# A change to a kernel

A Trainium2 kernel in raw Bass. Each change is traced through the code before it is run; then its result is given, and at the end why.

## The inputs

From the reference program:

~~~python
D_MODEL = 1024
BATCH = 1
SEQ = 512
DEPTH = 1
DEC_BATCH = 8
DEC_SEQ = 8
PAST_LEN = 2048
PAGE_SIZE = 128
R_HEAD_DIM = 64
R_HEADS = D_MODEL // (2 * R_HEAD_DIM)
R_WIDTH = R_HEADS * R_HEAD_DIM
DECAY_LORA = 64
AAA_LORA = 64
GATE_LORA = 128
LNX_EPS = 64e-5
F_HEAD_DIM = 64
F_HEADS = D_MODEL // (2 * F_HEAD_DIM)
F_WIDTH = F_HEADS * F_HEAD_DIM
Q_BLOCK = 128
N_EXPERTS = 64
TOP_K = 6
N_GROUPS = 8
TOPK_GROUPS = 4
EXPERT_FF = 256
SHARED_FF = 256
ROUTED_SCALE = 2.5
NORM_EPS = 1e-6
OFF_R = 0
OFF_K = OFF_R + R_WIDTH
OFF_V = OFF_K + R_WIDTH
OFF_WLO = OFF_V + R_WIDTH
OFF_ALO = OFF_WLO + DECAY_LORA
OFF_GLO = OFF_ALO + AAA_LORA
R_COLS = OFF_GLO + GATE_LORA
OFF_FQ = R_COLS
OFF_FK = OFF_FQ + F_WIDTH
OFF_FV = OFF_FK + F_WIDTH
OFF_FF = OFF_FV + F_WIDTH
OFF_GR = OFF_FF + F_HEADS
OFF_GF = OFF_GR + D_MODEL
IN_COLS = OFF_GF + D_MODEL
kernel_name = 'rwkv7_fox_moe_adaln_step'
F32 = jnp.float32
~~~

The reference program's inputs, by name, type and shape:

~~~text
x_prompt: float32 [1, 512, 1024]
x_sample: float32 [8, 8, 1024]
c_prompt: float32 [1, 1024]
c_sample: float32 [8, 1024]
cache_k: float32 [160, 128, 8, 64]
cache_v: float32 [160, 128, 8, 64]
cache_logf: float32 [160, 128, 8]
page_table: int32 [8, 16]
state_wkv: float32 [8, 8, 64, 64]
state_shift: float32 [8, 1024]
w_ada: float32 [1024, 6144]
b_ada: float32 [6144]
norm1_g: float32 [1024]
w_in: float32 [1024, 5384]
mu_shift: float32 [1792]
w0: float32 [512]
w_w2: float32 [64, 512]
a0: float32 [512]
w_a2: float32 [64, 512]
w_g2: float32 [128, 512]
k_k: float32 [512]
k_a: float32 [512]
r_k: float32 [8, 64]
lnx_w: float32 [512]
lnx_b: float32 [512]
b_f: float32 [8]
w_br_r: float32 [512, 1024]
w_br_f: float32 [512, 1024]
w_out: float32 [1024, 1024]
norm2_g: float32 [1024]
w_router: float32 [1024, 64]
e_bias: float32 [64]
w_exp_gate: float32 [64, 1024, 256]
w_exp_up: float32 [64, 1024, 256]
w_exp_down: float32 [64, 256, 1024]
w_sh_gate: float32 [1024, 256]
w_sh_up: float32 [1024, 256]
w_sh_down: float32 [256, 1024]
normf_g: float32 [1024]
~~~

## The kernel

This version passes the check below. Parts that the changes do not touch are left out, as marked.

~~~python
from contextlib import ExitStack
import numpy as np
import concourse.bass as bass
from concourse import mybir
ALU = mybir.AluOpType
ACT = mybir.ActivationFunctionType
AX = mybir.AxisListType
F32 = mybir.dt.float32
I32 = mybir.dt.int32
U32 = mybir.dt.uint32
D = 1024
DC = D // 128
NP_ = 512
NB = 8
NS = 8
NSM = NB * NS
NT = NP_ + NSM
NTP = NP_ // 128
NTT = NTP + 1
H = 8
HD = 64
W = H * HD
NPAIR = H // 2
# ... lines 24 to 26 left out
NCOL = NT + NB
# ... lines 28 to 50 left out
def tile_rows(i):
    return 128 if i < NTP else NSM
def build(nc, t, o):
    ctx = ExitStack()
    with ctx:
        ARENA = 53156
        arena = ctx.enter_context(nc.sbuf_tensor("arena", [128, ARENA], F32))
        psum = ctx.enter_context(nc.psum_tensor("psum", [128, 8, 512], F32))
        def view(off, *dims):
            n = int(np.prod(dims))
            assert off + n <= ARENA, (off, dims)
            a = arena[:, off:off + n]
            if len(dims) == 2:
                a = a.rearrange("p (a b) -> p a b", a=dims[0])
            elif len(dims) == 3:
                a = a.rearrange("p (a b c) -> p a b c", a=dims[0], b=dims[1])
            return a
# ... lines 68 to 74 left out
        def scratch(name, shape, dt=F32):
            return nc.dram_tensor(name, shape, dt).ap()
        ident, ones = take(128), take(128)
# ... lines 78 to 94 left out
        e_mid, e_end = take(NPAIR, NTP), take(NPAIR, NTP)
# ... lines 96 to 100 left out
        CONST = at[0]
# ... lines 102 to 105 left out
        hT = take(DC, NCOL)
        PM = take(RCH, NT)
        qT, kT, vtok = take(NPAIR, NT), take(NPAIR, NT), take(NTT, W)
        ring0 = at[0]
        wring = [take(DC, 512) for _ in range(3)]
        wdown = view(ring0 + 5632, DC, 320)
        small0 = at[0]
        KK, AA, LW, CC, GG, BV = [take(NPAIR, NT) for _ in range(6)]
# ... lines 114 to 117 left out
        PM0 = CONST + DC * NCOL
# ... lines 119 to 126 left out
        sstate = view(small0 + 4 * 2304 + 1300, D)[0:NB]
        slot2 = ring0 + 2 * DC * 512
        fT = view(slot2 + 2600, NT)
        ktok = view(slot2, NTT, W)
        lftok = view(slot2 + 2560, NTT, H)
        lora_wa, lora_g = view(small0 + 5 * 2304, W), view(small0 + 5 * 2304 + W, W)
        exp_neg = [view(slot2 + 600 * k, NT) for k in range(2)]
        rows_l = [view(slot2 + 1200 + 512 * k, 512) for k in range(2)]
# ... lines 135 to 149 stand in the diff
        Pb, PTb = [view(small0 + 5 * 2304 + 512 * k, 512) for k in range(2)], [view(small0 + 5 * 2304 + 1024 + 512 * k, 512) for k in range(2)]
        lf_pages, rev = view(small0 + 4 * 2304, PG, H), view(small0 + 4 * 2304 + 1024, H, PG)
        yfT = CC
        vpage = [view(ring0 + 2048 * k, 4, W) for k in range(5)]
        kpage = [view(PM0, 4, W), view(PM0 + 2048, 4, W), view(ring0 + 5 * 2048, 4, W)]
        KTb = [view(PM0 + 4096 + 512 * k, 512) for k in range(6)]
        Ssb = [view(at_q, PAST + 64) for at_q in (QKV0, small0)]
        revT = view(small0 + PAST + 64, PAST)[0:64]
# ... lines 158 to 251 left out
        ada_rows = sem("ada_rows")
# ... lines 253 to 257 left out
        v_ps, v_out, f_act, lf_done = sem("v_ps"), sem("v_out"), sem("f_act"), sem("lf_done")
# ... lines 259 to 265 left out
        rk_in, rk_ps, t1_ready, e_ready, prep_done = sem("rk_in"), sem("rk_ps"), sem("t1_ready"), sem("e_ready"), sem("prep_done")
        kv_stored = sem("kv_stored")
        tm_ps, tm_out, at_ps, at_out = sem("tm_ps"), sem("tm_out"), sem("at_ps"), sem("at_out")
        ml_done, p_ps, p_out, dt_ps, t_add = sem("ml_done"), sem("p_ps"), sem("p_out"), sem("dt_ps"), sem("t_add")
        s0_ready, r_ps, r_out, u_ps, u_out = sem("s0_ready"), sem("r_ps"), sem("r_out"), sem("u_ps"), sem("u_out")
        y_ps, y_out, s_ps, s_out = sem("y_ps"), sem("y_out"), sem("s_ps"), sem("s_out")
        st_ps, st_out = sem("st_ps"), sem("st_out")
        ro_ps, ro_out = sem("ro_ps"), sem("ro_out")
        x_ready, x_ps, x_out, w_ps, w_out_ = sem("x_ready"), sem("x_ps"), sem("x_out"), sem("w_ps"), sem("w_out_")
# ... lines 275 to 299 left out
        def levels(i):
            return 7 if i < NTP else 3
        def lv(i, m, g):
            return 14 * i + 2 * m + g + 1
        def lvp(i, m, g):
            return 12 * i + 2 * (m - 1) + g + 1
# ... lines 306 to 312 left out
        def _(sp):
            def load(dst, src, s):
                sp.dma_start(dst, src).then_inc(s, 16)
            def store(dst, src, s=out_sem):
                sp.dma_start(dst, src).then_inc(s, 16)
# ... lines 318 to 320 left out
            def weights(n):
# ... lines 322 to 326 left out
                if kind == "ada":
                    src = t['w_ada'].rearrange("(p c) n -> p c n", c=DC)[:, :, 512 * j:512 * j + 512]
                elif kind == "in":
                    a, b = in_cols[j]
                    slot = slot[:, :, 0:b - a]
                    src = t['w_in'].rearrange("(p c) n -> p c n", c=DC)[:, :, a:b]
                elif kind == "gate":
                    src = t['w_in'].rearrange("(p c) n -> p c n", c=DC)[:, :, j:j + 512]
                elif kind == "out":
                    src = t['w_out'].rearrange("(c p) n -> p c n", p=128)[:, :, 512 * j:512 * j + 512]
                elif kind == "shared":
                    slot = slot.rearrange("p c n -> p (c n)")
                    load(slot[:, 0:2048].rearrange("p (c n) -> p c n", c=DC), t['w_sh_gate'].rearrange("(p c) n -> p c n", c=DC), landed)
                    slot, src = slot[:, 2048:4096].rearrange("p (c n) -> p c n", c=DC), t['w_sh_up'].rearrange("(p c) n -> p c n", c=DC)
                elif kind == "down":
                    slot = wdown.rearrange("p c n -> p (c n)")
                    load(slot[:, 2048:2560].rearrange("p (c n) -> p c n", c=DC), t['w_router'].rearrange("(p c) n -> p c n", c=DC), landed)
                    slot, src = slot[:, 0:2048].rearrange("p (c n) -> p c n", c=2), t['w_sh_down'].rearrange("(p c) n -> p c n", c=2)
# ... lines 345 to 367 left out
            for i in range(NTT):
# ... lines 369 to 374 left out
                store(vd, vtok[0:r, i, :], kv_stored)
                sp.wait_ge(lf_out, i + 1)
                store(kd, ktok[0:r, i, :], kv_stored)
                store(ld, lftok[0:r, i, :], kv_stored)
# ... lines 379 to 384 stand in the diff
                if j + 2 < 12:
                    weights(8 + j + 2)
                    ada_bias(j + 2)
                sp.wait_ge(ada_rows, j - 3)
# ... lines 389 to 395 stand in the diff
                         t['state_wkv'][b, 2 * p:2 * p + 2].rearrange("h i j -> i h j"), lora_landed)
            sp.wait_ge(w_out_, 1)
            store(o['wkv_prompt'][0].rearrange("h i j -> i h j"), prompt_state.rearrange("i (h j) -> i h j", h=H))
            for p in range(NPAIR):
                for half in range(2):
                    sp.wait_ge(w_out_, 2 + 2 * p + half)
# ... lines 402 to 407 stand in the diff
                number = [sp.value_load(table[:, NPG * b + 4 * g + k:NPG * b + 4 * g + k + 1], min_val=0, max_val=159) for k in range(4)]
                if q >= 3:
                    sp.wait_ge(kt_tr, 4 * (q - 3) + 4)
                for k in range(4):
                    load(kpage[q % 3][:, k:k + 1, :], t['cache_k'].rearrange("n s h d -> n s (h d)")[bass.ds(number[k], 1)]
# ... lines 413 to 462 left out
            def load_down(e, u):
                src = t['w_exp_down'][bass.ds(e, 1)]
# ... lines 465 to 510 left out
        def _(pool):
            params = [(mu_c, 'mu_shift'), (w0c, 'w0'), (a0c, 'a0'), (kkc, 'k_k'), (kac, 'k_a'), (rkc, 'r_k'),
                      (lwc, 'lnx_w'), (lbc, 'lnx_b')]
            for dst, name in params:
                src = t[name] if name != 'r_k' else t[name].rearrange("h d -> (h d)")
                pool.dma_start(dst, src.rearrange("(c p) -> p c", p=128)).then_inc(par_landed, 16)
# ... lines 517 to 519 left out
            def then(ins):
                n[0] += 1
                ins.then_inc(order_pool, 1)
                pool.wait_ge(order_pool, n[0])
# ... lines 524 to 549 left out
            for i in range(NTT):
                T = tile_rows(i)
                for m in range(levels(i)):
                    for g in range(2):
                        if m == 0:
                            pool.wait_ge(at_out, 8 * i + 4 * g + 4)
                            if i > 0:
                                pool.wait_ge(p_ps, lv(i - 1, levels(i - 1) - 1, g))
                        elif m == 1:
# ... lines 559 to 565 stand in the diff
            pool.indirect_dma_start(lf_pages.rearrange("g s h -> g (s h)"), None, t['cache_logf'].rearrange("n s h -> n (s h)"),
                                    bass.IndirectOffsetOnAxis(page_ids, 0)).then_inc(lf_landed, 16)
            pool.wait_ge(table_landed, 16)
# ... lines 569 to 592 left out
            def gather(item, u, first=False):
# ... lines 594 to 597 left out
                if u == 0:
                    pool.indirect_dma_start(hg[0], None, h2D, bass.IndirectOffsetOnAxis(g_idx[0], 0),
                                            bounds_check=item + (NT - 1), oob_is_err=False).then_inc(hg_landed[0], 16)
                else:
                    pool.indirect_dma_start(hg[1][:, 0:512], None, h2D.rearrange("t (s d) -> (t s) d", s=2), bass.IndirectOffsetOnAxis(g_idx[1], 0),
                                            bounds_check=item + (2 * NT - 1), oob_is_err=False).then_inc(hg_landed[1], 16)
# ... lines 604 to 632 left out
        def _(act):
            n = [0]
            def then(ins):
                n[0] += 1
                ins.then_inc(order_act, 1)
                act.wait_ge(order_act, n[0])
            signalled = {at_ex.name: 32}
            def done(ins, s):
                signalled[s.name] = signalled.get(s.name, 0) + 1
                ins.then_inc(s, 1)
                act.wait_ge(s, signalled[s.name])
# ... lines 644 to 652 left out
            for i in range(NTT + 1):
                T = tile_rows(i) if i < NTT else NB
                for half in range(2):
                    act.wait_ge(tr1, 2 * i + half + 1)
                    src = psum[:, 2 + 2 * (i % 2) + half, 0:4 * T].rearrange("p (c s) -> p c s", c=4)
# ... lines 658 to 689 left out
            for q in range(3 * NPAIR):
                act.wait_ge(lora_ps, q + 1)
                p, k = q // 3, q % 3
                for a, b, bank in ((0, NP_, 2 * (q % 3)), (NP_, NT, 2 * (q % 3) + 1)):
                    src = psum[:, bank, 0:b - a]
# ... lines 695 to 701 left out
            def ada_part(j):
# ... lines 703 to 705 left out
                act.activation(part_l[j % 2], psum[:, 6 + j % 2, :], ACT.Copy).then_inc(ada_cp, 1)
            def ada_row(j):
# ... lines 708 to 710 left out
                act.activation(rows_l[j % 2][0:NB + 1], psum[0:NB + 1, 4 + j % 2, :], ACT.Copy).then_inc(ada_rows, 1)
            def kk_root(p):
                act.wait_ge(kk_n2, p + 1)
                act.activation(BV[:, p, 0:NP_], psum[:, 2 * (p % 2), :], ACT.Sqrt)
                act.activation(BV[:, p, NP_:], psum[:, 2 * (p % 2) + 1, 0:NSM], ACT.Sqrt).then_inc(kk_norm, 1)
            def decays(p):
                act.wait_ge(t1_ready, p + 1)
                if p >= 2:
                    act.wait_ge(prep_done, p - 1)
# ... lines 720 to 722 left out
                act.activation(CC[:, p, :], CC[:, p, :], ACT.Exp).then_inc(e_ready, 1)
# ... lines 724 to 726 left out
            act.wait_ge(kv_stored, 16 * 3 * NTT)
# ... lines 728 to 746 left out
            ada_row(9)
            decays(3)
            ada_part(11)
# ... lines 750 to 760 stand in the diff
                        if lvp(i, m, g) > 2:
# ... lines 762 to 773 stand in the diff
            act.wait_ge(ro_ps, 1)
            act.activation(ro_sb[:, 0], psum[:, 2, 0:256], ACT.Copy).then_inc(ro_out, 1)
            act.activation(ro_sb[:, 1], psum[:, 3, 0:256], ACT.Copy).then_inc(ro_out, 1)
            act.wait_ge(ro_ps, 1 + 1)
            act.activation(Rb[0:NSM].rearrange("s a b -> s (a b)"), psum[0:NSM, 4, :], ACT.Copy).then_inc(ro_out, 1)
            act.wait_ge(u_ps, NTP + 1)
            act.activation(Ub[0:NSM].rearrange("s a b -> s (a b)"), psum[0:NSM, 3, :], ACT.Copy).then_inc(u_out, 1)
            for q in range(1 + 2 * NPAIR):
                act.wait_ge(w_ps, q + 1)
                dst = prompt_state if q == 0 else (KK if q % 2 else AA)[0:HD, (q - 1) // 2, 0:512]
                act.activation(dst, psum[0:HD, 6 + q % 2, :], ACT.Copy).then_inc(w_out_, 1)
            for p in range(NPAIR):
                act.wait_ge(ln_in, p + 1)
                act.activation(khat[:, p, :], YT[:, p, :], ACT.Square).then_inc(ln_sq, 1)
            for p in range(NPAIR):
                act.wait_ge(ln_var, p + 1)
                act.activation(khat[:, p, 0:NP_], psum[:, 4 + 2 * (p % 2), :], ACT.Sqrt, bias=epsx, scale=1.0 / HD)
                act.activation(khat[:, p, NP_:], psum[:, 5 + 2 * (p % 2), 0:NSM], ACT.Sqrt, bias=epsx, scale=1.0 / HD).then_inc(ln_sd, 1)
            act.wait_ge(yr_done, NPAIR)
            for j in range(NTP * H):
# ... lines 794 to 799 left out
                if j >= 1:
# ... lines 801 to 804 left out
                    act.activation(PTb[(j - 1) % 2][:, 0:kw], psum[:, 2 + (j - 1) % 2, 0:kw], ACT.Copy).then_inc(at_pt, 1)
            act.wait_ge(at_tp, NTP * H)
            act.activation(PTb[1], psum[:, 3, :], ACT.Copy).then_inc(at_pt, 1)
            def evacuate_keys(j):
# ... lines 809 to 811 left out
                act.activation(KTb[j % 6], psum[:, 0, :], ACT.Copy).then_inc(kte[0], 1)
# ... lines 813 to 827 left out
            for b in range(NB + 1):
# ... lines 829 to 841 left out
                if b >= 1:
                    act.wait_ge(ot_ps, b)
                    for e in range(2):
                        sl, c0 = slice(64 * e, 64 * e + 64), NP_ + NS * (b - 1)
# ... lines 846 to 848 left out
            for m in range(DC):
                for k in range(2):
# ... lines 851 to 854 left out
                    b0 = 2 * (j % 4)
# ... lines 856 to 862 left out
            for i in range(NTT):
                T = tile_rows(i)
                for half in range(2):
                    act.wait_ge(tr1, 12 + 2 * i + half + 1)
                    src = psum[:, 2 * (i % 2) + half, 0:4 * T].rearrange("p (c s) -> p c s", c=4)
                    act.activation(hT[:, 4 * half:4 * half + 4, 128 * i:128 * i + T], src, ACT.Copy).then_inc(ev1, 1)
            act.wait_ge(pool_route, 1)
            for i in range(NTT):
                T = tile_rows(i)
                act.wait_ge(lg_ps, i + 1)
                act.activation(score[0:T, i, :], psum[0:T, 6 + i % 2, 0:NE], ACT.Sigmoid).then_inc(f_act, 1)
            for i in range(NTT):
                T = tile_rows(i)
# ... lines 876 to 950 left out
        def _(dve):
            n = [0]
            def then(ins):
                n[0] += 1
                ins.then_inc(order_dve, 1)
                dve.wait_ge(order_dve, n[0])
            signalled = {h_ready.name: NTT, at_oe.name: 16, lf_done.name: 1}
            def done(ins, s):
                signalled[s.name] = signalled.get(s.name, 0) + 1
                ins.then_inc(s, 1)
                dve.wait_ge(s, signalled[s.name])
# ... lines 962 to 974 left out
            def ada_wide(j):
                dve.wait_ge(ada_bc, j + 1)
                for kind, r in ((0, 128), (1, NSM)):
                    dst, src = bcast[0:r, kind, j // 2, 512 * (j % 2):512 * (j % 2) + 512], psum[0:r, 2 + 2 * (j % 3) + kind, :]
# ... lines 979 to 1041 left out
            for i in range(NTT):
                dve.wait_ge(v_ps, i + 1)
# ... lines 1044 to 1075 left out
            for p in range(NPAIR):
# ... lines 1077 to 1080 left out
                dve.scalar_tensor_tensor(AA[:, p, :], AA[:, p, :], -1.0, exp_neg[p % 2], ALU.mult, ALU.mult)
                dve.tensor_tensor(k, k, exp_neg[p % 2], ALU.mult)
                dve.tensor_tensor(r, r, CC[:, p, :], ALU.mult)
                dve.wait_ge(rk_ps, p + 1)
# ... lines 1085 to 1129 stand in the diff
            dve.wait_ge(y_ps, NTP + 1)
            dve.wait_ge(ro_out, 2)
            done(dve.tensor_tensor(YT[:, :, NP_:], psum[:, 6, 0:256].rearrange("p (a t) -> p a t", a=NPAIR),
                              ro_sb[:, 1].rearrange("p (a t) -> p a t", a=NPAIR), ALU.add), y_out)
            own = same[0:NSM, 3, 0:NSM:NS].unsqueeze(2).broadcast_to([NSM, NB, HD])
            dve.wait_ge(u_out, NTP + 1)
            for h in range(H):
                if h >= 2:
# ... lines 1138 to 1144 stand in the diff
                    p = h // 2
                    dve.wait_ge(x_ps, h + 1)
                    st = rho[:, p, 0:512]
                    then(dve.tensor_tensor(st, st, psum[:, p % 2, :], ALU.add))
                    st3 = st.rearrange("p (b i) -> p b i", b=NB)
                    done(dve.tensor_tensor(st3, st3, CC[:, p, NP_ + NS - 1:NT:NS].unsqueeze(2).broadcast_to([128, NB, HD]), ALU.mult), x_out)
# ... lines 1151 to 1174 left out
            def past_queries():
# ... lines 1176 to 1179 left out
                for p in range(NPAIR):
                    then(dve.memset(qblk[p].rearrange("p b x -> p (b x)"), 0.0))
                    for e in range(2):
                        sl = slice(64 * e, 64 * e + 64)
# ... lines 1184 to 1284 left out
            def shared_product(i):
                T = tile_rows(i)
# ... lines 1287 to 1460 left out
        def _(pe):
# ... lines 1462 to 1498 left out
            for i in range(NTT + 1):
                T = tile_rows(i) if i < NTT else NB
# ... lines 1501 to 1504 left out
                for c in range(DC):
                    src = x_all[0:T, i, c::DC] if i < NTT else sstate[:, c::DC]
# ... lines 1507 to 1538 left out
            for i in range(NTT):
# ... lines 1540 to 1544 left out
                pe.transpose(psum[0:r, 4 + i % 2, 0:H], fT[0:H, 128 * i:128 * i + r], ident[0:H, 0:H]).then_inc(kt_ps, 1)
# ... lines 1546 to 1549 left out
            for q in range(3 * NPAIR):
# ... lines 1551 to 1556 left out
                pe.matmul(psum[:, 2 * (q % 3) + 1, 0:NSM], lhs, rhs[:, NP_:], start=True, stop=True).then_inc(lora_ps, 1)
# ... lines 1558 to 1560 left out
            for p in range(NPAIR):
# ... lines 1562 to 1565 left out
                pe.matmul(psum[:, 2 * (p % 2) + 1, 0:NSM], blk64, BV[:, p, NP_:], start=True, stop=True).then_inc(kk_n2, 1)
            def rk_sum(p):
                pe.wait_ge(rk_in, p + 1)
                pe.wait_ge(kk_norm, NPAIR)
                if p >= 2:
                    pe.wait_ge(prep_done, p - 1)
                pe.matmul(psum[:, 2 * (p % 2), :], blk64, BV[:, p, 0:NP_], start=True, stop=True)
                pe.matmul(psum[:, 1 + 2 * (p % 2), 0:NSM], blk64, BV[:, p, NP_:], start=True, stop=True).then_inc(rk_ps, 1)
# ... lines 1574 to 1585 left out
            ada_late(10)
            ada_rows_of(9)
            rk_sum(3)
# ... lines 1589 to 1675 stand in the diff
            pe.wait_ge(at_out, 8 * NTT)
            for p in range(NPAIR):
                if p >= 2:
                    pe.wait_ge(st_out, p - 1)
                for b in range(NB):
                    ins = pe.transpose(psum[:, p % 2, 64 * b:64 * b + 64], state_rows(p, b), ident[0:HD, 0:HD])
                ins.then_inc(st_ps, 1)
            pe.wait_ge(st_out, NPAIR)
            for p in range(NPAIR):
                for b in range(NB):
                    for e in range(2):
                        sl, c0 = slice(64 * e, 64 * e + 64), NP_ + NS * b
                        st = rho[sl, p, 64 * b:64 * b + 64]
                        for bank, src in ((2, KK), (3, rho)):
                            ins = pe.matmul(psum[sl, bank, 64 * p + NS * b:64 * p + NS * b + NS], st, src[sl, p, c0:c0 + NS],
                                            start=True, stop=True)
            ins.then_inc(ro_ps, 1)
            pe.wait_ge(ro_out, 2)
            for p in range(NPAIR):
                ins = pe.transpose(psum[0:N, 4, 128 * p:128 * p + 128], ro_sb[:, 0, 64 * p:64 * p + 64], ident)
# ... lines 1696 to 1702 stand in the diff
                ins = pe.matmul(psum[0:N, 3, 64 * h:64 * h + 64], TI[h][0:N, 1, 0:N], Rb[0:N, h, :], start=True, stop=True)
            ins.then_inc(u_ps, 1)
            pe.wait_ge(u_out, NTP + 1)
# ... lines 1706 to 1713 stand in the diff
                pe.wait_ge(x_ready, h + 1)
# ... lines 1715 to 1722 stand in the diff
                if q >= 2:
                    pe.wait_ge(w_out_, q - 1)
                if q > 0:
                    pe.wait_ge(x_out, (q - 1) // 2 + 1)
                for k in range(4):
                    p = (q - 1) // 2
                    b = 4 * ((q - 1) % 2) + k
                    src = Sst[:, k, :] if q == 0 else rho[:, p, 64 * b:64 * b + 64]
# ... lines 1731 to 1734 left out
            for p in range(NPAIR):
# ... lines 1736 to 1738 left out
                pe.matmul(psum[:, 2 * (p % 2) + 1, 0:NSM], blk64, YT[:, p, NP_:], start=True, stop=True).then_inc(ln_mu, 1)
            for p in range(NPAIR):
# ... lines 1741 to 1744 left out
                pe.matmul(psum[:, 5 + 2 * (p % 2), 0:NSM], blk64, khat[:, p, NP_:], start=True, stop=True).then_inc(ln_var, 1)
# ... lines 1746 to 1748 left out
            def scores(j):
                qt, h = j // H, j % H
                p, sl, kw = h // 2, slice(64 * (h % 2), 64 * (h % 2) + 64), 128 * (qt + 1)
# ... lines 1752 to 1756 left out
                pe.matmul(dst[:, kw - 128:kw], ident, low_neg, start=False, stop=True).then_inc(at_sc, 1)
            def outputs(j):
                qt, h = j // H, j % H
                p, sl = h // 2, slice(64 * (h % 2), 64 * (h % 2) + 64)
# ... lines 1761 to 1856 left out
            def turn_output(b):
# ... lines 1858 to 1860 left out
                pe.transpose(psum[:, 7, 128:256], Osb, ident).then_inc(ot_ps, 1)
            for j in range(4):
                turn_keys(j)
            for b in range(NB + 1):
# ... lines 1865 to 1870 left out
                if b < NB:
                    group(4 * b + 2)
                if b >= 1:
# ... lines 1874 to 1879 stand in the diff
            pe.wait_ge(br_landed, 16)
            for m in range(DC):
                wr, wf = landed(20 + 2 * (m // 4)), landed(21 + 2 * (m // 4))
                c = slice(128 * (m % 4), 128 * (m % 4) + 128)
                for k, (w, col, src, n) in enumerate(((wr, c, hT, DC), (w_brr, slice(128 * m, 128 * m + 128), YT, NPAIR),
                                                      (wf, c, hT, DC), (w_brf, slice(128 * m, 128 * m + 128), yfT, NPAIR))):
                    j = 4 * m + k
                    b0 = 2 * (j % 4)
# ... lines 1888 to 1909 left out
            for i in range(NTT):
                T = tile_rows(i)
# ... lines 1912 to 1920 left out
            for i in range(NTT):
                T = tile_rows(i)
# ... lines 1923 to 1929 left out
            def shared(i):
                T = tile_rows(i)
# ... lines 1932 to 2063 left out
    arrays, ins, outs = {}, {}, {}
# ... lines 2065 to 2067 left out
        ins[name] = nc.dram_tensor(f"in_{name}", a.shape, _mybir.dt.from_np(a.dtype), kind="ExternalInput").ap()
# ... lines 2069 to 2073 left out
~~~

## The check

Each version is built for the chip and then run in the instruction-level simulator with its race detector on. The run must end, and the outputs must be finite and agree with the reference within bounds. A version can fail by a data race, a semaphore race, a deadlock, NaN or inf, wrong values, a read of memory that it has not written, or a refusal by the build. The simulator fills memory that was never written with NaN and refuses most reads of bytes that still belong to an earlier tile. The race detector takes semaphore waits and drains, with what follows from them, as order. Queue order serves between TensorE's matmuls and transposes, except in the row-tile case below; on another engine it does not order a compute instruction's write after an earlier compute instruction's read, whatever the distance. It also counts as data races, when nothing orders them, two engines on one PSUM bank and 32-partition quadrant, reads included; two matmuls from different row tiles of one tiling mode into one bank and quadrant; and two Pool instructions in which different Q7 cores both read or both write the same 16 partitions, the cores being counted from each operand's start partition. A wait on an engine's compute instruction covers its earlier compute instructions. Most reads of SBUF or PSUM bytes last written under another tensor's name are refused, padding included.

## Change 1, to the kernel above

~~~diff
--- before.py
+++ after.py
@@ -135,15 +135,17 @@
         part_l = [view(slot2 + 2224 + 512 * k, 512) for k in range(2)]
         Rb, Ub = view(ring0, H, HD), view(ring0 + 512, H, HD)
         Sst, S0 = view(ring0 + 1024, NPAIR, HD), view(ring0 + 1280, NPAIR, HD)
-        TM = view(ring0 + 1536, NPAIR, 3, 128)
+        TM = [[view(ring0 + 1536 + 384 * p, 3, 128) for p in range(NPAIR)],
+              [view(PM0 + 12 * NT + 384 * p, 3, 128) for p in range(3)] + [view(small0 - 1024, 3, 128)]]
         AT0 = ring0 + 1536 + 1536
-        AT = view(AT0, H, 4 * 128)
+        AT = [view(AT0, H, 4 * 128), view(CONST, H, 4 * 128)]
+        hD = scratch("hD", (128, DC * NCOL))
         TI0 = AT0 + 4096
         TI = [view(TI0 + h * 256, 2, 128) for h in range(H)]
         TIg = [view(TI0 + g * 1024, 4, 2, 128) for g in range(2)]
         TP = [view(TI0 + 2048 + g * 512, 4, 128) for g in range(2)]
         ML = [view(TI0 + 3072 + g * 512, 4, 128) for g in range(2)]
-        assert TI0 + 4096 <= small0
+        assert TI0 + 4096 <= small0 - 1024
         ro_sb = view(TI0 + 2048, 2, 256)
         prompt_state = view(TI0 + 3072, 512)[0:HD]
         YT = LW
@@ -379,6 +381,8 @@
             def ada_bias(j):
                 load(rows_l[j % 2][64:65], t['b_ada'].rearrange("(a n) -> a n", a=1)[:, 512 * j:512 * j + 512], w_landed[j % 2])
             sp.wait_ge(kv_stored, 16 * 3 * NTT)
+            sp.wait_ge(v_ps, NTT + 1)
+            store(hD, hT.rearrange("p c n -> p (c n)"), kv_stored)
             ada_bias(4)
             ada_bias(5)
             for j in range(4, 12):
@@ -389,7 +393,7 @@
                 if j >= 5:
                     sp.wait_ge(mod_stored, 16 * (j - 4))
                 store(modD[:, 512 * j:512 * j + 512], rows_l[j % 2][0:NB + 1], mod_stored)
-            sp.wait_ge(s_ps, NTP)
+            sp.wait_ge(r_ps, NTP)
             for p in range(NPAIR):
                 for b in range(NB):
                     load(state_rows(p, b).rearrange("i (h j) -> i h j", h=2),
@@ -402,6 +406,7 @@
                     for b in range(4 * half, 4 * half + 4):
                         store(o['wkv_sample'][b, 2 * p:2 * p + 2].rearrange("h i j -> i h j"),
                               state_rows(p, b).rearrange("i (h j) -> i h j", h=2))
+            load(hT.rearrange("p c n -> p (c n)"), hD, kv_stored)
             sp.wait_ge(table_landed, 16)
             def pages(q):
                 b, g = q // 4, q % 4
@@ -559,7 +564,7 @@
                             pool.wait_ge(t_add, lv(i, 0, g))
                         else:
                             pool.wait_ge(p_ps, lv(i, m - 1, g))
-                        pool.tensor_tensor(ML[g][0:T, :, 0:T], AT[0:T, 4 * g:4 * g + 4, 0:T],
+                        pool.tensor_tensor(ML[g][0:T, :, 0:T], AT[i % 2][0:T, 4 * g:4 * g + 4, 0:T],
                                            level[0:T, m, 0:T].unsqueeze(1).broadcast_to([T, 4, T]), ALU.mult).then_inc(ml_done, 1)
             pool.wait_ge(par_landed, 16 * 10)
             pool.wait_ge(yr_done, NPAIR)
@@ -750,11 +755,17 @@
             ada_row(10)
             ada_row(11)
             act.wait_ge(mod_stored, 16 * 8)
-            for i in range(NTT):
+            def turned(i):
                 T = tile_rows(i)
                 for p in range(NPAIR):
                     act.wait_ge(tm_ps, 4 * i + p + 1)
-                    act.activation(TM[0:T, p].rearrange("s a b -> s (a b)"), psum[0:T, p % 2, 0:384], ACT.Copy).then_inc(tm_out, 1)
+                    act.activation(TM[i % 2][p][0:T].rearrange("s a b -> s (a b)"), psum[0:T, 2 + p % 2, 0:384], ACT.Copy).then_inc(tm_out, 1)
+            turned(0)
+            for i in range(NTT):
+                T = tile_rows(i)
+                if i > 0:
+                    act.wait_ge(u_ps, i)
+                    act.activation(Ub.rearrange("s a b -> s (a b)"), psum[:, 2, :], ACT.Copy).then_inc(u_out, 1)
                 for m in range(1, levels(i)):
                     for g in range(2):
                         act.wait_ge(p_ps, lv(i, m, g))
@@ -762,12 +773,12 @@
                             act.wait_ge(dt_ps, lvp(i, m, g) - 2)
                         act.activation(TP[g][0:T, :, 0:T], psum[0:T, 4 + g, :].rearrange("s (h t) -> s h t", h=4)[:, :, 0:T],
                                        ACT.Copy).then_inc(p_out, 1)
-                if i < NTP:
-                    act.wait_ge(r_ps, i + 1)
-                    act.activation(Rb[:, 0::2, :], psum[:, 2, 0:256].rearrange("s (a b) -> s a b", a=NPAIR), ACT.Copy)
-                    act.activation(Rb[:, 1::2, :], psum[:, 6, 0:256].rearrange("s (a b) -> s a b", a=NPAIR), ACT.Copy).then_inc(r_out, 1)
-                    act.wait_ge(u_ps, i + 1)
-                    act.activation(Ub.rearrange("s a b -> s (a b)"), psum[:, 3, :], ACT.Copy).then_inc(u_out, 1)
+                    if m == 3:
+                        turned(i + 1)
+                    if m == 4:
+                        act.wait_ge(r_ps, i + 1)
+                        act.activation(Rb[:, 0::2, :], psum[:, 2, 0:256].rearrange("s (a b) -> s a b", a=NPAIR), ACT.Copy)
+                        act.activation(Rb[:, 1::2, :], psum[:, 3, 0:256].rearrange("s (a b) -> s a b", a=NPAIR), ACT.Copy).then_inc(r_out, 1)
             for p in range(NPAIR):
                 act.wait_ge(st_ps, p + 1)
                 act.activation(rho[:, p, 0:512], psum[:, p % 2, :], ACT.Copy).then_inc(st_out, 1)
@@ -1085,45 +1096,63 @@
                 dve.tensor_tensor(BV[:, p, 0:NP_], psum[:, 2 * (p % 2), :], PM[:, 2 * NPAIR + p, 0:NP_], ALU.mult)
                 done(dve.tensor_tensor(BV[:, p, NP_:], psum[:, 1 + 2 * (p % 2), 0:NSM], PM[:, 2 * NPAIR + p, NP_:],
                                        ALU.mult), prep_done)
-            dve.wait_ge(kv_stored, 16 * 3 * NTT)
-            for i in range(NTT):
+            def masked_pairs(i, heads):
                 T = tile_rows(i)
                 mask = mask_p if i < NTP else mask_s
-                for h in range(H):
+                for h in heads:
                     dve.wait_ge(at_ps, 8 * i + h + 1)
-                    dve.tensor_tensor(AT[0:T, h].rearrange("s (a t) -> s a t", a=4)[:, :, 0:T],
+                    dve.tensor_tensor(AT[i % 2][0:T, h].rearrange("s (a t) -> s a t", a=4)[:, :, 0:T],
                                       psum[0:T, 2 + h % 2, :].rearrange("s (a t) -> s a t", a=4)[:, :, 0:T],
                                       mask[0:T, :, 0:T], ALU.mult).then_inc(at_out, 1)
+            def level_added(i, m, g):
+                T = tile_rows(i)
+                if m == 0:
+                    dve.wait_ge(p_ps, lv(i, 0, g))
+                    idb = ident[0:T, 0:T].unsqueeze(1).broadcast_to([T, 4, T])
+                    dve.tensor_tensor(TIg[g][0:T, :, 0, 0:T],
+                                      psum[0:T, 4 + g, :].rearrange("s (h t) -> s h t", h=4)[:, :, 0:T], idb, ALU.add)
+                    done(dve.tensor_tensor(TIg[g][0:T, :, 1, 0:T], ML[g][0:T, :, 0:T], idb, ALU.add), t_add)
+                    return
+                dve.wait_ge(dt_ps, lvp(i, m, g))
+                if m < levels(i) - 1:
+                    for k in range(2):
+                        dst = TIg[g][0:T, 2 * k:2 * k + 2, :, 0:T]
+                        src = psum[0:T, (6, 0)[g] + k, :].rearrange("s (h a t) -> s h a t", h=2, a=2)[:, :, :, 0:T]
+                        ins = dve.tensor_tensor(dst, dst, src, ALU.add)
+                else:
+                    dst = TIg[g][0:T, :, 1, 0:T]
+                    ins = dve.tensor_tensor(dst, dst, psum[0:T, (6, 0)[g], :].rearrange("s (h t) -> s h t", h=4)[:, :, 0:T],
+                                            ALU.add)
+                done(ins, t_add)
+            def outputs_kept(i):
+                dve.wait_ge(y_ps, i + 1)
+                dve.tensor_copy(YT[:, :, 128 * i:128 * i + 128], psum[:, 3, :].rearrange("p (a t) -> p a t", a=NPAIR)).then_inc(y_out, 1)
+            def state_kept(i):
+                dve.wait_ge(s_ps, i + 1)
+                then(dve.tensor_tensor(Sst, S0, psum[:, 2, 0:256].rearrange("p (a t) -> p a t", a=NPAIR), ALU.add))
+                done(dve.tensor_tensor(Sst, Sst, CC[:, :, 128 * i + 127:128 * i + 128].broadcast_to([128, NPAIR, HD]), ALU.mult), s_out)
+            def state_scaled(i):
+                if i == 0:
+                    done(dve.memset(S0.rearrange("p a b -> p (a b)"), 0.0), s0_ready)
+                else:
+                    done(dve.tensor_tensor(S0, Sst, e_mid[:, :, i:i + 1].broadcast_to([128, NPAIR, HD]), ALU.mult), s0_ready)
+            dve.wait_ge(kv_stored, 16 * (3 * NTT + 1))
+            masked_pairs(0, range(H))
+            state_scaled(0)
+            for i in range(NTT):
                 for m in range(levels(i)):
                     for g in range(2):
-                        if m == 0:
-                            dve.wait_ge(p_ps, lv(i, 0, g))
-                            idb = ident[0:T, 0:T].unsqueeze(1).broadcast_to([T, 4, T])
-                            dve.tensor_tensor(TIg[g][0:T, :, 0, 0:T],
-                                              psum[0:T, 4 + g, :].rearrange("s (h t) -> s h t", h=4)[:, :, 0:T], idb, ALU.add)
-                            done(dve.tensor_tensor(TIg[g][0:T, :, 1, 0:T], ML[g][0:T, :, 0:T], idb, ALU.add), t_add)
-                            continue
-                        dve.wait_ge(dt_ps, lvp(i, m, g))
-                        if m < levels(i) - 1:
-                            for k in range(2):
-                                dst = TIg[g][0:T, 2 * k:2 * k + 2, :, 0:T]
-                                src = psum[0:T, (6, 0)[g] + k, :].rearrange("s (h a t) -> s h a t", h=2, a=2)[:, :, :, 0:T]
-                                ins = dve.tensor_tensor(dst, dst, src, ALU.add)
-                        else:
-                            dst = TIg[g][0:T, :, 1, 0:T]
-                            ins = dve.tensor_tensor(dst, dst, psum[0:T, (6, 0)[g], :].rearrange("s (h t) -> s h t", h=4)[:, :, 0:T],
-                                                    ALU.add)
-                        done(ins, t_add)
-                if i < NTP:
-                    if i == 0:
-                        done(dve.memset(S0.rearrange("p a b -> p (a b)"), 0.0), s0_ready)
-                    else:
-                        done(dve.tensor_tensor(S0, Sst, e_mid[:, :, i:i + 1].broadcast_to([128, NPAIR, HD]), ALU.mult), s0_ready)
-                    dve.wait_ge(y_ps, i + 1)
-                    dve.tensor_copy(YT[:, :, 128 * i:128 * i + 128], psum[:, 4, :].rearrange("p (a t) -> p a t", a=NPAIR)).then_inc(y_out, 1)
-                    dve.wait_ge(s_ps, i + 1)
-                    then(dve.tensor_tensor(Sst, S0, psum[:, 5, 0:256].rearrange("p (a t) -> p a t", a=NPAIR), ALU.add))
-                    done(dve.tensor_tensor(Sst, Sst, CC[:, :, 128 * i + 127:128 * i + 128].broadcast_to([128, NPAIR, HD]), ALU.mult), s_out)
+                        level_added(i, m, g)
+                    if i > 0 and m == 1:
+                        outputs_kept(i - 1)
+                    if i > 0 and m == 2:
+                        state_kept(i - 1)
+                        if i < NTP:
+                            state_scaled(i)
+                    if m == 5:
+                        masked_pairs(i + 1, range(0, 4))
+                    if m == 6:
+                        masked_pairs(i + 1, range(4, 8))
             dve.wait_ge(ro_ps, 2 + 1)
             dve.wait_ge(ro_out, 2 + 1)
             done(dve.tensor_tensor(Rb[0:NSM], Rb[0:NSM], psum[0:NSM, 5, :].rearrange("s (h i) -> s h i", h=H), ALU.add), r_out_s)
@@ -1138,7 +1167,7 @@
                     dve.wait_ge(x_ps, h - 1)
                 xv, xu = khat[0:NSM, 2 * (h % 2), 0:512], khat[0:NSM, 2 * (h % 2) + 1, 0:512]
                 dve.tensor_tensor(xv.rearrange("s (b i) -> s b i", b=NB),
-                                  TM[0:NSM, h // 2, 0, 64 * (h % 2):64 * (h % 2) + 64].unsqueeze(1).broadcast_to([NSM, NB, HD]), own, ALU.mult)
+                                  TM[0][h // 2][0:NSM, 0, 64 * (h % 2):64 * (h % 2) + 64].unsqueeze(1).broadcast_to([NSM, NB, HD]), own, ALU.mult)
                 done(dve.tensor_tensor(xu.rearrange("s (b i) -> s b i", b=NB),
                                        Ub[0:NSM, h].unsqueeze(1).broadcast_to([NSM, NB, HD]), own, ALU.mult), x_ready)
                 if h % 2 == 1:
@@ -1589,87 +1618,120 @@
             ada_late(11)
             ada_rows_of(10)
             ada_rows_of(11)
-            pe.wait_ge(prep_done, NPAIR)
-            pe.wait_ge(ada_rows, 8)
-            for i in range(NTT):
+            def turned(i):
                 T = tile_rows(i)
                 cols = slice(128 * i, 128 * i + T)
-                if i > 0:
-                    pe.wait_ge(t_add, lv(i - 1, levels(i - 1) - 1, 1))
+                if i >= 2:
+                    pe.wait_ge(y_out, i - 1)
+                    pe.wait_ge(s_out, i - 1)
                 for p in range(NPAIR):
-                    if i > 0 or p >= 2:
+                    if p >= 2:
                         pe.wait_ge(tm_out, 4 * i + p - 1)
                     for k, src in enumerate((vT, khat, AA)):
-                        ins = pe.transpose(psum[0:T, p % 2, 128 * k:128 * k + 128], src[:, p, cols], ident)
+                        ins = pe.transpose(psum[0:T, 2 + p % 2, 128 * k:128 * k + 128], src[:, p, cols], ident)
                     ins.then_inc(tm_ps, 1)
-                if i > 0:
-                    pe.wait_ge(r_out, i)
-                    pe.wait_ge(u_out, i)
-                for h in range(H):
+            def pairwise(i, heads):
+                T = tile_rows(i)
+                cols = slice(128 * i, 128 * i + T)
+                for h in heads:
                     p, sl = h // 2, slice(64 * (h % 2), 64 * (h % 2) + 64)
-                    if i > 0 or h >= 2:
+                    if h == 0:
+                        pe.wait_ge(tm_out, 4 * i + 4)
+                        if i > 0:
+                            pe.wait_ge(r_out, i)
+                    if h >= 2:
                         pe.wait_ge(at_out, 8 * i + h - 1)
                     for k, (a, b) in enumerate(((AA, KK), (AA, rho), (khat, KK), (khat, rho))):
                         ins = pe.matmul(psum[0:T, 2 + h % 2, 128 * k:128 * k + T], a[sl, p, cols], b[sl, p, cols],
                                         start=True, stop=True)
                     ins.then_inc(at_ps, 1)
-                if i > 0:
-                    pe.wait_ge(y_out, i)
-                    pe.wait_ge(s_out, i)
-                pe.wait_ge(tm_out, 4 * i + 4)
-                for m in range(levels(i)):
-                    for g in range(2):
-                        pe.wait_ge(ml_done, lv(i, m, g))
-                        if m > 0:
-                            pe.wait_ge(t_add, lv(i, m - 1, g))
-                        for k in range(4):
-                            ins = pe.matmul(psum[0:T, 4 + g, 128 * k:128 * k + T], ML[g][0:T, k, 0:T],
-                                            TI[4 * g + k][0:T, 0, 0:T] if m else ident[0:T, 0:T], start=True, stop=True)
-                        ins.then_inc(p_ps, 1)
-                    for g in range(2):
-                        if m == 0:
-                            continue
-                        pe.wait_ge(p_out, lvp(i, m, g))
-                        for k in range(4):
-                            T0, Tt = TI[4 * g + k][0:T, 0, 0:T], TI[4 * g + k][0:T, 1, 0:T]
-                            b0 = (6, 0)[g]
-                            if m < levels(i) - 1:
-                                o0 = 256 * (k % 2)
-                                pe.matmul(psum[0:T, b0 + k // 2, o0:o0 + T], Tt, TP[g][0:T, k, 0:T], start=True, stop=True)
-                                ins = pe.matmul(psum[0:T, b0 + k // 2, o0 + 128:o0 + 128 + T], TP[g][0:T, k, 0:T], Tt,
-                                                start=True, stop=True)
-                            else:
-                                ins = pe.matmul(psum[0:T, b0, 128 * k:128 * k + T], TP[g][0:T, k, 0:T], Tt, start=True, stop=True)
-                        ins.then_inc(dt_ps, 1)
-                if i == NTP:
-                    continue
+            def level_products(i, m, g):
+                T = tile_rows(i)
+                pe.wait_ge(ml_done, lv(i, m, g))
+                if m > 0:
+                    pe.wait_ge(t_add, lv(i, m - 1, g))
+                for k in range(4):
+                    dst = psum[0:T, 4 + g, 128 * k:128 * k + T]
+                    if m == 0:
+                        ins = pe.transpose(dst, ML[g][0:T, k, 0:T], ident[0:T, 0:T])
+                    else:
+                        ins = pe.matmul(dst, ML[g][0:T, k, 0:T], TI[4 * g + k][0:T, 0, 0:T], start=True, stop=True)
+                ins.then_inc(p_ps, 1)
+            def level_updates(i, m, g):
+                T = tile_rows(i)
+                pe.wait_ge(p_out, lvp(i, m, g))
+                for k in range(4):
+                    T0, Tt = TI[4 * g + k][0:T, 0, 0:T], TI[4 * g + k][0:T, 1, 0:T]
+                    b0 = (6, 0)[g]
+                    if m < levels(i) - 1:
+                        o0 = 256 * (k % 2)
+                        pe.matmul(psum[0:T, b0 + k // 2, o0:o0 + T], Tt, TP[g][0:T, k, 0:T], start=True, stop=True)
+                        ins = pe.matmul(psum[0:T, b0 + k // 2, o0 + 128:o0 + 128 + T], TP[g][0:T, k, 0:T], Tt,
+                                        start=True, stop=True)
+                    else:
+                        ins = pe.matmul(psum[0:T, b0, 128 * k:128 * k + T], TP[g][0:T, k, 0:T], Tt, start=True, stop=True)
+                ins.then_inc(dt_ps, 1)
+            def carried(i):
+                cols = slice(128 * i, 128 * i + 128)
                 pe.wait_ge(s0_ready, i + 1)
-                pe.wait_ge(at_out, 8 * i + 8)
+                if i + 1 < NTT:
+                    pe.wait_ge(tm_out, 4 * i + 8)
                 for h in range(H):
                     p, sl = h // 2, slice(64 * (h % 2), 64 * (h % 2) + 64)
-                    dst = psum[:, (2, 6)[h % 2], 64 * p:64 * p + 64]
+                    dst = psum[:, 2 + h % 2, 64 * p:64 * p + 64]
                     pe.matmul(dst, KK[sl, p, cols], S0[sl, p, :], start=True, stop=False)
-                    ins = pe.matmul(dst, AT[:, h, 256:384], TM[:, p, 0, sl], start=False, stop=True)
+                    ins = pe.matmul(dst, AT[i % 2][:, h, 256:384], TM[i % 2][p][:, 0, sl], start=False, stop=True)
                 ins.then_inc(r_ps, 1)
-                pe.wait_ge(r_out, i + 1)
+            def solved(i):
+                pe.wait_ge(at_out, 8 * i + 16)
                 pe.wait_ge(t_add, lv(i, 6, 1))
                 for h in range(H):
-                    ins = pe.matmul(psum[:, 3, 64 * h:64 * h + 64], TI[h][:, 1, :], Rb[:, h, :], start=True, stop=True)
+                    ins = pe.matmul(psum[:, 2, 64 * h:64 * h + 64], TI[h][:, 1, :], Rb[:, h, :], start=True, stop=True)
                 ins.then_inc(u_ps, 1)
+            def outputs_of(i):
+                cols = slice(128 * i, 128 * i + 128)
                 pe.wait_ge(u_out, i + 1)
                 for h in range(H):
                     p, sl = h // 2, slice(64 * (h % 2), 64 * (h % 2) + 64)
-                    dst = psum[sl, 4, 128 * p:128 * p + 128]
+                    dst = psum[sl, 3, 128 * p:128 * p + 128]
                     pe.matmul(dst, S0[sl, p, :], rho[sl, p, cols], start=True, stop=False)
-                    pe.matmul(dst, TM[:, p, 0, sl], AT[:, h, 384:512], start=False, stop=False)
-                    ins = pe.matmul(dst, Ub[:, h, :], AT[:, h, 128:256], start=False, stop=True)
+                    pe.matmul(dst, TM[i % 2][p][:, 0, sl], AT[i % 2][:, h, 384:512], start=False, stop=False)
+                    ins = pe.matmul(dst, Ub[:, h, :], AT[i % 2][:, h, 128:256], start=False, stop=True)
                 ins.then_inc(y_ps, 1)
+            def state_of(i):
                 for h in range(H):
                     p, sl = h // 2, slice(64 * (h % 2), 64 * (h % 2) + 64)
-                    dst = psum[sl, 5, 64 * p:64 * p + 64]
-                    pe.matmul(dst, TM[:, p, 1, sl], TM[:, p, 0, sl], start=True, stop=False)
-                    ins = pe.matmul(dst, TM[:, p, 2, sl], Ub[:, h, :], start=False, stop=True)
+                    dst = psum[sl, 2, 64 * p:64 * p + 64]
+                    pe.matmul(dst, TM[i % 2][p][:, 1, sl], TM[i % 2][p][:, 0, sl], start=True, stop=False)
+                    ins = pe.matmul(dst, TM[i % 2][p][:, 2, sl], Ub[:, h, :], start=False, stop=True)
                 ins.then_inc(s_ps, 1)
+            pe.wait_ge(prep_done, NPAIR)
+            pe.wait_ge(ada_rows, 8)
+            turned(0)
+            pairwise(0, range(H))
+            for i in range(NTT):
+                if i > 0:
+                    solved(i - 1)
+                for m in range(levels(i)):
+                    for g in range(2):
+                        level_products(i, m, g)
+                    if i > 0 and m == 1:
+                        outputs_of(i - 1)
+                    if i > 0 and m == 2:
+                        state_of(i - 1)
+                    if m == 3:
+                        turned(i + 1)
+                    if m == 4:
+                        carried(i)
+                    if m == 5:
+                        pairwise(i + 1, range(0, 4))
+                    if m == 6:
+                        pairwise(i + 1, range(4, 6))
+                    if m > 0:
+                        for g in range(2):
+                            level_updates(i, m, g)
+                    if m == 6:
+                        pairwise(i + 1, range(6, 8))
             N = NSM
             pe.wait_ge(lora_landed, 48 + 16 * NPAIR * NB)
             pe.wait_ge(t_add, lv(NTP, 2, 1))
@@ -1696,7 +1758,7 @@
             ins.then_inc(ro_ps, 1)
             for h in range(H):
                 p, sl = h // 2, slice(64 * (h % 2), 64 * (h % 2) + 64)
-                ins = pe.matmul(psum[0:N, 5, 64 * h:64 * h + 64], AT[0:N, h, 256:256 + N], TM[0:N, p, 0, sl], start=True, stop=True)
+                ins = pe.matmul(psum[0:N, 5, 64 * h:64 * h + 64], AT[0][0:N, h, 256:256 + N], TM[0][p][0:N, 0, sl], start=True, stop=True)
             ins.then_inc(ro_ps, 1)
             pe.wait_ge(r_out_s, 1)
             for h in range(H):
@@ -1706,8 +1768,8 @@
             for h in range(H):
                 p, sl = h // 2, slice(64 * (h % 2), 64 * (h % 2) + 64)
                 dst = psum[sl, 6, N * p:N * p + N]
-                pe.matmul(dst, TM[0:N, p, 0, sl], AT[0:N, h, 384:384 + N], start=True, stop=False)
-                ins = pe.matmul(dst, Ub[0:N, h, :], AT[0:N, h, 128:128 + N], start=False, stop=True)
+                pe.matmul(dst, TM[0][p][0:N, 0, sl], AT[0][0:N, h, 384:384 + N], start=True, stop=False)
+                ins = pe.matmul(dst, Ub[0:N, h, :], AT[0][0:N, h, 128:128 + N], start=False, stop=True)
             ins.then_inc(y_ps, 1)
             for h in range(H):
                 p, sl = h // 2, slice(64 * (h % 2), 64 * (h % 2) + 64)
@@ -1715,8 +1777,8 @@
                 if h >= 4:
                     pe.wait_ge(x_out, p - 1)
                 xv, xu = khat[0:N, 2 * (h % 2), 0:512], khat[0:N, 2 * (h % 2) + 1, 0:512]
-                pe.matmul(psum[sl, p % 2, :], TM[0:N, p, 1, sl], xv, start=True, stop=False)
-                pe.matmul(psum[sl, p % 2, :], TM[0:N, p, 2, sl], xu, start=False, stop=True).then_inc(x_ps, 1)
+                pe.matmul(psum[sl, p % 2, :], TM[0][p][0:N, 1, sl], xv, start=True, stop=False)
+                pe.matmul(psum[sl, p % 2, :], TM[0][p][0:N, 2, sl], xu, start=False, stop=True).then_inc(x_ps, 1)
             pe.wait_ge(y_out, NTP + 1)
             pe.wait_ge(s_out, NTP)
             for q in range(1 + 2 * NPAIR):
@@ -1874,6 +1936,7 @@
                     turn_output(b - 1)
                 if b < NB:
                     group(4 * b + 3)
+            pe.wait_ge(kv_stored, 16 * (3 * NTT + 2))
             pe.wait_ge(yf_out, NB)
             pe.wait_ge(nw_out, NB)
             pe.wait_ge(sc_out, 4 * NB)
~~~

### Trace

1. The hunks, in order.
 - Views: TM becomes two sets of four (ring0+1536; PM0+12*NT for three, small0-1024 for the fourth). AT becomes two (AT0, CONST). DRAM scratch `hD` is new, and the assert on TI0 tightens.
 - SP: waits `v_ps` NTT+1, then stores hT to `hD` on `kv_stored`. The state load waits `r_ps` instead of `s_ps`. hT is reloaded after the `wkv_sample` stores.
 - Pool: ML reads `AT[i % 2]`.
 - ACT: `turned(i)` copies from banks 2/3, called at start and at m == 3. The Rb copy moves to m == 4 (banks 2/3), and the Ub copy to the start of the next i (bank 2).
 - DVE: helpers. `masked_pairs(i + 1, ...)` runs at m == 5 and 6, `outputs_kept` (bank 3) at m == 1, `state_kept` (bank 2) at m == 2.
 - DVE sample part: `TM[0]`.
 - PE: helpers interleaved with the levels. Level 0 uses a transpose. Sample code uses `TM[0]` and `AT[0]`. There is a new wait on `kv_stored` 16*(3*NTT+2).

2. Space. ring0 spans 3*8*512 = 12288 columns, so small0-1024 = ring0+11264. TI0+4096 = ring0+1536+1536+4096+4096 = ring0+11264, so the assert holds with equality. TM[1][3] takes 384 columns there. Three TM blocks take PM0+6912 to PM0+8064. If RCH is 14 (R_COLS 1792/128), PM ends at 14*576 = 8064 exactly. AT[1] needs 4096 columns and hT has 8*584 = 4672. No overlap with TI or small0 follows.

3. Does an older user of small0-1024 still read when TM[1][3] is written? part_l[1] is slot2+2736 to +3248, overlapping slot2+3072. ACT writes it in `ada_part(11)`, and PE reads it in `ada_rows_of(11)`. TM[1][3] is written after `tm_ps`, which comes later on PE. `kpage[2]` (ring0+10240 on) is loaded by SP only after `w_out_` 9, past every TM[1] read. This place closes.

4. Is hT intact when it is used again? DVE waits `kv_stored` 16*(3*NTT+1) before any mask, so AT[1] writes follow the save. PE's earlier reads of the region precede its `at_ps` for chunk 1. The reload follows the last `w_out_` wait, which follows all AT[1] reads, and PE waits 272 before the gate products. ACT's 240 is met before the `hD` store is issued, because SP has waited for 240 itself. Whether `v_ps` reaches NTT+1 is in left-out lines.

5. State load after `r_ps` NTP. `carried(i)` runs at m == 4 for i = 0..3, so `r_ps` reaches 4. The stores and `dst = ... (KK if q % 2 else AA)[0:HD, ...]` show the state rows in KK and AA columns 0:512. After `carried(3)` only column 512 and beyond of those tensors are read by `pairwise(4)`, while outputs use rho and S0. The earlier wait suffices.

6. PSUM banks 2/3 at the start. `turned(0)` writes banks 2, 3, 2, 3, with tm_out waits 1 and 2 at p = 2, 3. `pairwise(0)` waits tm_out 4, then at_out 1..6 for h = 2..7. DVE runs `masked_pairs(0, range(H))` before the level loop, so those waits are met. at_out becomes 8.

7. i = 0, levels 0 to 4. Pool waits at_out 4 and 8, so PE's ml_done wait covers the readers of banks 2/3 before `turned(1)`. At m = 3 PE issues products, then `turned(1)`. ACT has only `p_out` copies of level 3 ahead of its `turned(1)`, and these need p_ps 7 and 8, already issued. At p = 2 PE waits tm_out 5, which is reachable. At m = 4 `carried(0)` waits s0_ready 1 and tm_out 8, both reachable. ACT then copies Rb and r_out becomes 1. After `level_updates(0,4,*)`, dt_ps is lvp(0,4,1) = 8, and DVE finishes t_add for level 4.

8. i = 0, m = 5 on PE. Products are issued, then `if m == 5: pairwise(i + 1, range(0, 4))`, and only below it `if m > 0: ... level_updates(i, m, g)`. Heads 0 and 1 of chunk 1 wait tm_out 8 and r_out 1 and are issued. Head 2 executes `pe.wait_ge(at_out, 8 * i + h - 1)` with i = 1, so at_out >= 9. Can DVE deliver that ninth mask first?

9. i = 0, m = 5 on DVE. The body is `for g in range(2): level_added(i, m, g)` and then, after both g, `if m == 5: masked_pairs(i + 1, range(0, 4))`. `level_added(0,5,0)` waits `dt_ps` at lvp(0,5,0) = 0+8+0+1 = 9. dt_ps stands at 8. Its ninth increment comes from `level_updates(0,5,0)`, which sits behind the stalled head 2 in PE's program.

10. Does another instruction break the cycle? The printed increments of at_out come only from `masked_pairs`, and those of dt_ps only from `level_updates`. ACT's p_out for level 5 and Pool's ML for level 6 do not raise either. Sequencer waits hold the rest of their own stream, so PE cannot reach level_updates and DVE cannot reach masked_pairs. The question resolves as a closed cycle: PE needs at_out 9, DVE needs dt_ps 9.

11. Contrast with m = 6. `pairwise(i + 1, range(4, 6))` would wait at_out 11 and 12, which level 5's masks give, and heads 6, 7 come after the updates, matching DVE's masks of 4..7. That level would be consistent, but execution does not get there.

12. Remaining places, briefly. `solved(i-1)` precedes the level 0 products that DVE awaits before overwriting TI. S0 is rewritten only after s_ps. `turned(i+1)` waits y_out and s_out i, delivered at m = 1, 2. `TM[0]` and `AT[0]` match chunk 4's parity. The level 0 transpose has fp32 operands in SBUF and output in PSUM, and bank 4/5 columns 128*k. None adds an earlier fault.

13. Ranking: no printed race precedes the stall, and the cycle of steps 8 to 10 needs no particular timing, being met in the first chunk at level 5 on every schedule. The forecast is that PE and DVE will stop waiting for each other.

Verdict before the run: it deadlocks (chance of passing: 3 in 100).

### Result

The version deadlocked.

~~~text
DeadlockException: Deadlock detected!
simulate(): machine quiescent with 42 timeline(s) still parked — deadlock:
  core 0 I-174: parked on SemWait { wait: SyncWait { sync_type: semaphore, id: 163, ant_name: Some("r_ps"), wait_mode: sem_ge_imm, wait_value: Some(4), wait_reg: None }, receive_overhead_ns: 0 }
  core 0 I-2449: parked on SemWait { wait: SyncWait { sync_type: semaphore, id: 156, ant_name: Some("at_out"), wait_mode: sem_ge_imm, wait_value: Some(12), wait_reg: None }, receive_overhead_ns: 8 }
  core 0 I-4916: parked on SemWait { wait: SyncWait { sync_type: semaphore, id: 158, ant_name: Some("p_ps"), wait_mode: sem_ge_imm, wait_value: Some(13), wait_reg: None }, receive_overhead_ns: 4 }
  core 0 I-6456: parked on SemWait { wait: SyncWait { sync_type: semaphore, id: 160, ant_name: Some("dt_ps"), wait_mode: sem_ge_imm, wait_value: Some(9), wait_reg: None }, receive_overhead_ns: 7 }
  core 0 I-9457: parked on SemWait { wait: SyncWait { sync_type: semaphore, id: 156, ant_name: Some("at_out"), wait_mode: sem_ge_imm, wait_value: Some(9), wait_reg: None }, receive_overhead_ns: 29 }
[cut]
~~~

## Trying a fix

Steps 8 to 10 found it: `at_out` 9 is PE's parked wait, `dt_ps` 9 is DVE's. Heads 2 and 3 must follow `level_updates`. A hidden race is also mended: sample products write bank 2 without waiting for `state_kept(3)`; `s_out` NTP supplies that order.

~~~diff
--- before.py
+++ after.py
@@ -1725,5 +1725,5 @@
                         carried(i)
                     if m == 5:
-                        pairwise(i + 1, range(0, 4))
+                        pairwise(i + 1, range(0, 2))
                     if m == 6:
                         pairwise(i + 1, range(4, 6))
@@ -1731,4 +1731,6 @@
                         for g in range(2):
                             level_updates(i, m, g)
+                    if m == 5:
+                        pairwise(i + 1, range(2, 4))
                     if m == 6:
                         pairwise(i + 1, range(6, 8))
@@ -1736,4 +1738,5 @@
             pe.wait_ge(lora_landed, 48 + 16 * NPAIR * NB)
             pe.wait_ge(t_add, lv(NTP, 2, 1))
+            pe.wait_ge(s_out, NTP)
             pe.wait_ge(at_out, 8 * NTT)
             for p in range(NPAIR):
~~~

Level 5 updates now raise `dt_ps` to 9 and 10 before head 2 asks for `at_out` 9, so DVE reaches its masks; level 6 then finds 11 and 12. The added `s_out` wait is met by `state_kept(3)`, whose `s_ps` PE issued earlier, and it precedes the bank 2 sample products. The remaining risk is an overlap in left-out views, or another order fault in later chunks; neither shows in the printed lines. Chance of passing: 83 in 100.

The patched version passed the check.

The run confirms that the cycle is gone and that the program ends with outputs in bounds; it was not run on a chip. The patch cures the fault and gives up the issue of heads 2 and 3 ahead of level 5's updates. Its added wait also holds the state transposes into banks 0 and 1, which `state_kept(3)` does not read. "Heads 2 and 3 must follow `level_updates`" is too strong: moving DVE's masks of heads 0 and 1 ahead of `level_added` would also serve. No run tested `pe.wait_ge(s_out, NTP)` alone, and no message reports the race that it orders: that race is read from the code.

## Why change 1 failed

The waits of in-order engine programs may not close a cycle: an awaited increment may not lie behind a wait that only a later instruction of the waiting engine can meet, directly or through other engines. The rule comes from the code's waits. Before the change both engines finished all eight heads of a chunk before its first level, so mask and level waits could not cross. A chip would hang too, though this was not run there.

The trace in hindsight. The forecast was right, and steps 8 to 10 decided it. Step 2 assumed RCH = 14, which the printed lines do not show. Step 4 left open whether `v_ps` reaches NTT+1; SP is parked at `r_ps` 4, after that wait, so it did.

Step 12 was too brief about the end. `state_kept(3)` reads bank 2 after `level_added(4, 2, 1)`, so PE's wait on `t_add` lv(4, 2, 1) does not cover it, and the `ro_ps` matmuls write bank 2 before the printed wait on `s_out` NTP. The failing run did not reach that race. The patched version orders it with an earlier `pe.wait_ge(s_out, NTP)`.

To carry over. When the next chunk's work is interleaved into a loop shared by two engines, write both programs in issue order through every level of a chunk and into the next chunk. Check for each wait that the awaited increment does not lie behind a wait that the waiting engine must itself feed later.
